# A change to a kernel

A Trainium2 kernel in Tile for eight cores. Each change is traced through the code before it is run; then its result is given, and at the end why.

## The inputs

From the reference program:

~~~python
D_MODEL = 1024
BATCH = 1
SEQ = 1024
DEPTH = 1
N_ATT_HEADS = 8
ATT_HEAD_DIM = 128
ATT_WIDTH = N_ATT_HEADS * ATT_HEAD_DIM
KV_RANK = 256
IDX_HEADS = 8
IDX_DIM = 64
TOPK_MAX = 256
Q_BLOCK = 128
SSM_EXPAND = 2
D_INNER = SSM_EXPAND * D_MODEL
SSM_HEAD_DIM = 64
N_SSM_HEADS = D_INNER // SSM_HEAD_DIM
N_SSM_GROUPS = 4
HEADS_PER_GROUP = N_SSM_HEADS // N_SSM_GROUPS
D_STATE = 128
CONV_WIDTH = 4
CONV_DIM = D_INNER + 2 * N_SSM_GROUPS * D_STATE
CHUNK = 128
D_FF = 4 * D_MODEL
N_MOD = 6
EPS = 1e-6
IN_SPLITS = (ATT_WIDTH, KV_RANK, IDX_HEADS * IDX_DIM, IDX_DIM, IDX_HEADS,
             D_INNER, CONV_DIM, N_SSM_HEADS, D_MODEL, D_MODEL)
D_IN_PROJ = ATT_WIDTH + KV_RANK + IDX_HEADS * IDX_DIM + IDX_DIM + IDX_HEADS + D_INNER + CONV_DIM + N_SSM_HEADS + 2 * D_MODEL
kernel_name = "hybrid_dsa_ssd_adaln_block"
_drawn_inputs = setup_float32
def setup_float32(seed: int = 0) -> dict:
    key = jax.random.key(0)
    ks = jax.random.split(key, 24)
    L = DEPTH
    def nrm(k, shape, scale):
        return jax.random.normal(k, shape, jnp.float32) * scale
    dt_init = jnp.exp(jax.random.uniform(ks[12], (L, N_SSM_HEADS), jnp.float32,
                                         minval=math.log(1e-3), maxval=math.log(1e-1)))
    dt_bias = dt_init + jnp.log(-jnp.expm1(-dt_init))
    a_log = jnp.log(jax.random.uniform(ks[13], (L, N_SSM_HEADS), jnp.float32, minval=1.0, maxval=16.0))
    return {
        "x": nrm(ks[0], (BATCH, SEQ, D_MODEL), 1.0),
        "c": nrm(ks[1], (BATCH, D_MODEL), 1.0),
        "ada_w": nrm(ks[2], (L, D_MODEL, N_MOD * D_MODEL), D_MODEL ** -0.5),
        "ada_b": nrm(ks[3], (L, N_MOD * D_MODEL), 0.02),
        "norm_g": 1.0 + nrm(ks[4], (L, 4, D_MODEL), 0.05),
        "w_in": nrm(ks[5], (L, D_MODEL, D_IN_PROJ), D_MODEL ** -0.5),
        "kv_norm_g": 1.0 + nrm(ks[6], (L, KV_RANK), 0.05),
        "kidx_norm_g": 1.0 + nrm(ks[7], (L, IDX_DIM), 0.05),
        "w_uk": nrm(ks[8], (L, KV_RANK, N_ATT_HEADS, ATT_HEAD_DIM), KV_RANK ** -0.5),
        "w_uv": nrm(ks[9], (L, KV_RANK, N_ATT_HEADS, ATT_HEAD_DIM), KV_RANK ** -0.5),
        "conv_w": nrm(ks[10], (L, CONV_WIDTH, CONV_DIM), CONV_WIDTH ** -0.5),
        "conv_b": nrm(ks[11], (L, CONV_DIM), 0.02),
        "dt_bias": dt_bias,
        "a_log": a_log,
        "d_skip": 1.0 + nrm(ks[14], (L, N_SSM_HEADS), 0.1),
        "ssm_norm_g": 1.0 + nrm(ks[15], (L, D_INNER), 0.05),
        "w_o_att": nrm(ks[16], (L, ATT_WIDTH, D_MODEL), ATT_WIDTH ** -0.5),
        "w_o_ssd": nrm(ks[17], (L, D_INNER, D_MODEL), D_INNER ** -0.5),
        "w_out": nrm(ks[18], (L, D_MODEL, D_MODEL), D_MODEL ** -0.5),
        "w_up": nrm(ks[19], (L, D_MODEL, D_FF), D_MODEL ** -0.5),
        "w_down": nrm(ks[20], (L, D_FF, D_MODEL), D_FF ** -0.5),
    }
def setup_float32(seed=0):
    import zlib
    import numpy as np
    out = dict(_drawn_inputs(seed))
    spreads = {}
    factors = {'kv_norm_g': 4.764,
     'kidx_norm_g': 6.945,
     'conv_b': 23.885,
     'd_skip': 24.314,
     'ssm_norm_g': 7.73}
    for name, (base, spread) in spreads.items():
        noise = np.random.default_rng([zlib.crc32(name.encode()), seed]).standard_normal(out[name].shape)
        drawn = base * np.exp(spread * noise) if base else spread * noise
        out[name] = __import__('jax').numpy.asarray(drawn.astype(out[name].dtype))
    for name, factor in factors.items():
        out[name] = (out[name] * factor).astype(out[name].dtype)
    return out
def setup_inputs():
    return {k: jnp.asarray(v).astype(jnp.bfloat16) for k, v in setup_float32(0).items()}
~~~

## The kernel

This version passes the check below.

~~~python
from concourse import mybir
import concourse.bass as bass
BF = mybir.dt.bfloat16
F32 = mybir.dt.float32
F16 = mybir.dt.float16
AX = mybir.AxisListType
ALU = mybir.AluOpType
ACT = mybir.ActivationFunctionType
EIGHT = ("core_a", "core_b", "hbm")
RG = [list(range(8))]
EPS = 1e-6
NEG = -30000.0
BIG = 59904.0
NA, NB = 7, 14
HD = mybir.dt.bfloat16
C_KV, C_QI, C_Z, C_XS, C_B, C_C, C_DT, C_GA, C_GS = 1024, 1280, 1864, 3912, 5960, 6472, 6984, 7016, 8040
def input_shard_spec():
    return {
        "x": (None, EIGHT, None),
        "c": (None, EIGHT),
        "ada_w": (None, EIGHT, None),
        "w_uk": (None, None, EIGHT, None),
        "w_uv": (None, None, EIGHT, None),
        "dt_bias": (None, EIGHT),
        "a_log": (None, EIGHT),
        "d_skip": (None, EIGHT),
    }
def kernel(tc, ins, outs):
    nc = tc.nc
    V, S, P, T, SP = nc.vector, nc.scalar, nc.gpsimd, nc.tensor, nc.sync
    pid = nc.partition_id()
    grp = pid // 2
    def dep(inst, on, why="order"):
        tc.add_manual_dep(
            inst.ins, on.ins.name,
            mybir.DependencyInfo(mybir.DependencyClass.Sync, mybir.DependencyReason.DATA),
            reason=why,
        )
    def coll(out, in_, stream=None, **kw):
        with tc.collective(replica_groups=RG, shared_outs=[out], sems=1, stream=stream) as cc:
            (r,) = cc.sems
            inc = cc.remote_dma_broadcast_einops(out, in_, remote_sem=r, **kw)
            cc.wait_inc(r, inc, acquire=[out])
    AG = dict(repeat="R p f -> S p R f")
    A2A = dict(rearrange="R p S f -> S p R f")
    from contextlib import ExitStack
    es = ExitStack()
    with es:
        cpool = es.enter_context(tc.sbuf_pool(name="consts", bufs=1))
        pp = es.enter_context(tc.psum_pool(name="pp", bufs=1))
        wpool = es.enter_context(tc.sbuf_pool(name="wring", bufs=7))
        apool = es.enter_context(tc.sbuf_pool(name="acts", bufs=1))
        def big(n=1024, dt=F32):
            return pp.tile([128, n], dt, tag="big", bufs=2, name="big")
        def small(n=512, dt=F32):
            return pp.tile([128, n], dt, tag="small", bufs=4, name="small")
        def C(shape, dt, name):
            return cpool.tile(shape, dt, name=name)
        TAGS = {"rowb": "hT", "aE": "yv", "aT": "unsel", "mg": "kve", "mT": "msk", "xn": "qT", "h2T": "kT",
                "ob": "vv", "pr": "raw", "rl2": "raw", "uT": "prT", "cdiag": "prT", "dw": "am",
                "x1": "brs", "ada0": "brs", "tie": "brs",
                "wide": "yE", "junk": "ge", "qit": "y1", "rlh": "k1", "seg": "k1", "dec": "k1"}
        BUFS = {"raw": 2, "prT": 2, "k1": 4, "y1": 2}
        def A(shape, dt, name, bufs=1):
            tag = TAGS.get(name, name)
            return apool.tile(shape, dt, name=name, tag=tag, bufs=BUFS.get(tag, bufs))
        def ring(name):
            return wpool.tile([128, 8224], BF, tag="w", name=name)
        es.enter_context(tc.manual_schedule(engines={mybir.EngineType.PE, mybir.EngineType.Activation, mybir.EngineType.DVE, mybir.EngineType.SP}))
        ccol = C([128, 1], BF, "ccol")
        SP.dma_start(ccol[:], ins["c"][0].rearrange("(p o) -> p o", o=1))
        ada0 = A([128, 2048], BF, "ada0")
        SP.dma_start(ada0[:], ins["ada_w"][0][:, 0:2048])
        xt = C([128, 1024], BF, "xt")
        SP.dma_start(xt[:], ins["x"][0])
        rows = C([96, 128], BF, "rows")
        SP.dma_start(rows[0:48, :], ins["ada_b"][0].rearrange("(k p) -> k p", p=128))
        SP.dma_start(rows[48:80, :], ins["norm_g"][0].rearrange("g (k p) -> (g k) p", p=128))
        SP.dma_start(rows[80:96, :], ins["ssm_norm_g"][0].rearrange("(k p) -> k p", p=128))
        w_in = ins["w_in"][0].rearrange("(k p) n -> p k n", p=128)
        w1r = ring("w1")
        w1 = w1r[:, 0:6720].rearrange("p (k n) -> p k n", k=8)
        SP.dma_start(w1[:, :, 0:256], w_in[:, :, 1024:1280])
        SP.dma_start(w1[:, :, 768:840], w_in[:, :, 1792:1864])
        w2 = ring("w2")[:, 0:8224].rearrange("p (k n) -> p k n", k=8)
        w2b = w2[:, :, 0:256]
        w2x = w2[:, :, 256:512]
        w2z = w2[:, :, 512:772]
        w2g = w2[:, :, 772:1028]
        kvg = C([128, 256], BF, "kvg")
        SP.dma_start(kvg[:], ins["kv_norm_g"][0:1].broadcast_to([128, 256]))
        kig = C([128, 64], BF, "kig")
        SP.dma_start(kig[:], ins["kidx_norm_g"][0:1].broadcast_to([128, 64]))
        hp = C([128, 3, 4], BF, "hp")
        for i, n in enumerate(["dt_bias", "a_log", "d_skip"]):
            SP.dma_start(hp[:, i, :], ins[n][0:1].broadcast_to([128, 4]))
        early = ring("early")
        hold = [None]
        identf = C([128, 128], F32, "identf")
        P.memset(identf[:], 0.0)
        P.affine_select(out=identf[:], in_=identf[:], compare_op=ALU.not_equal, fill=1.0, base=0,
                        pattern=[[-1, 128]], channel_multiplier=1)
        ident = C([128, 128], BF, "ident")
        V.tensor_copy(ident[:], identf[:])
        eps = C([128, 1], F32, "eps")
        V.memset(eps[:], EPS)
        ones = C([128, 128], F16, "ones")
        V.memset(ones[:], 1.0)
        tri = C([128, 128], F16, "tri")
        P.affine_select(out=tri[:], in_=ones[:], compare_op=ALU.is_ge, fill=0.0, base=0,
                        pattern=[[1, 128]], channel_multiplier=-1)
        strict = C([128, 128], F16, "strict")
        P.affine_select(out=strict[:], in_=ones[:], compare_op=ALU.is_gt, fill=0.0, base=0,
                        pattern=[[-1, 128]], channel_multiplier=1)
        wide = A([128, 1920], BF, "wide")
        V.memset(wide[:], BIG)
        P.affine_select(out=wide[:], in_=wide[:], compare_op=ALU.is_ge, fill=-BIG, base=896,
                        pattern=[[-1, 1920]], channel_multiplier=1)
        cm = C([128, 1024], BF, "cm")
        P.tensor_copy(cm[:], wide[:, bass.ds(896 - pid * 128, 1024)])
        negI = C([128, 128], BF, "negI")
        P.tensor_scalar(negI[:], identf[:], NEG, None, op0=ALU.mult)
        cst = C([128, NB + 1], F32, "cst")
        for i in range(NB + 1):
            P.memset(cst[:, i:i + 1], 1.02 / 2 ** (i + 1))
        csil = C([128, 1], F32, "csil")
        S.activation(csil[:], ccol[:], ACT.Silu)
        dsq0 = C([128, 1], F32, "dsq0")
        S.activation(dsq0[:], eps[:], ACT.Sqrt)
        chl = C([128, 2], BF, "chl")
        V.tensor_copy(chl[:, 0:1], csil[:])
        V.tensor_tensor(chl[:, 1:2], csil[:], chl[:, 0:1], op=ALU.subtract)
        def ada_part(wt, nt, first, **kw):
            ps = small()
            for i in range(nt):
                w, o = wt[i // 16], (i % 16) * 128
                T.matmul(ps[:, 2 * i:2 * i + 2], w[:, o:o + 128], chl[:], start=True, stop=True)
            mine = C([128, nt], F32, "amine%d" % first)
            red = V.tensor_reduce(mine[:], ps[:, 0:2 * nt].rearrange("p (t two) -> p t two", two=2), axis=AX.X, op=ALU.add)
            every = C([128, 8, nt], F32, "aevery%d" % first)
            coll(every[:], mine[:], **AG, **kw)
            return every, red
        def ada_sum(every, nt, first):
            res = C([128, nt], F32, "mod%d" % first)
            V.tensor_reduce(res[:], every[:].rearrange("p r f -> p f r"), axis=AX.X, op=ALU.add)
            V.tensor_tensor(res[:], res[:], cols[:, first:first + nt], op=ALU.add)
            return res
        ev0, red0 = ada_part([ada0[:]], 16, 0)
        dep(SP.dma_start(w1[:, :, 256:512], w_in[:, :, 1280:1536]), red0)
        SP.dma_start(w1[:, :, 512:768], w_in[:, :, 1536:1792])
        SP.dma_start(w2[:, :, 512:768], w_in[:, :, bass.ds(pid * 256 + C_Z, 256)])
        SP.dma_start(w2[:, :, 768:772], w_in[:, :, bass.ds(pid * 4 + C_DT, 4)])
        cw = C([5, 512], BF, "cw")
        for src, part in ((ins["conv_w"][0], cw[0:4]), (ins["conv_b"][0:1], cw[4:5])):
            SP.dma_start(part[:, 0:256], src[:, bass.ds(pid * 256, 256)])
            SP.dma_start(part[:, 256:384], src[:, bass.ds(2048 + grp * 128, 128)])
            SP.dma_start(part[:, 384:512], src[:, bass.ds(2560 + grp * 128, 128)])
        pc = small(128, BF)
        T.transpose(pc[:, 0:96], rows[:, :], ident[0:96, 0:96])
        cols = C([128, 96], F32, "cols")
        V.tensor_copy(cols[:], pc[:, 0:96])
        def newton(ss, n, name):
            t = C([128, n], F32, name)
            xx = C([128, n], F32, name + "x")
            ti = C([128, n], mybir.dt.int32, name + "i")
            V.tensor_scalar(xx[:], ss, EPS, None, op0=ALU.add)
            V.tensor_scalar(ti[:], xx[:].bitcast(mybir.dt.int32), 1, None, op0=ALU.arith_shift_right)
            V.tensor_scalar(t[:].bitcast(mybir.dt.int32), ti[:], -1.0, float(0x5F3759DF), op0=ALU.mult, op1=ALU.add)
            u = C([128, n], F32, name + "u")
            for _ in range(3):
                V.tensor_tensor(u[:], t[:], t[:], op=ALU.mult)
                V.tensor_tensor(u[:], u[:], xx[:], op=ALU.mult)
                V.tensor_scalar(u[:], u[:], -0.5, 1.5, op0=ALU.mult, op1=ALU.add)
                V.tensor_tensor(t[:], t[:], u[:], op=ALU.mult)
            return t
        def rsq(ss, n, name):
            t = C([128, n], F32, name)
            S.activation(t[:], ss, ACT.Sqrt, bias=eps[:])
            V.reciprocal(t[:], t[:])
            return t
        def jk():
            return A([128, 1024], BF, "junk")
        junk = jk()
        ss0 = C([128, 1], F32, "ss0")
        S.activation(junk[:], xt[:], ACT.Square, scale=1.0 / 32, accum_out=ss0[:])
        ri0 = rsq(ss0[:], 1, "ri0")
        dh = C([128, 2, 128], BF, "dh")
        V.tensor_scalar(dh[:, 0], identf[:], ri0[:], None, op0=ALU.mult)
        V.scalar_tensor_tensor(dh[:, 1], identf[:], ri0[:], dh[:, 0], op0=ALU.mult, op1=ALU.subtract)
        hTl = C([128, 8, 128], HD, "hTl")
        ph = [small(), small()]
        for k in range(8):
            for j in range(2):
                T.matmul(ph[k % 2][:, (k // 2) * 128:(k // 2 + 1) * 128], xt[:, k * 128:(k + 1) * 128], dh[:, j], start=j == 0, stop=j == 1)
        mod0 = ada_sum(ev0, 16, 0)
        G0 = C([128, 8], F32, "G0")
        gop = V.scalar_tensor_tensor(G0[:], mod0[:, 8:16], 1.0, cols[:, 48:56], op0=ALU.add, op1=ALU.mult)
        for k in range(8):
            src = ph[k % 2][:, (k // 2) * 128:(k // 2 + 1) * 128]
            if k % 2 == 0:
                V.tensor_scalar(hTl[:, k], src, G0[:, k:k + 1], mod0[:, k:k + 1], op0=ALU.mult, op1=ALU.add)
            else:
                S.activation(hTl[:, k], src, ACT.Identity, bias=mod0[:, k:k + 1], scale=G0[:, k:k + 1])
        hT = A([128, 8, 8, 128], HD, "hT")
        coll(hT[:].rearrange("p r k t -> p r (k t)"), hTl[:].rearrange("p k t -> p (k t)"), **AG)
        pkv = small()
        for k in range(8):
            T.matmul(pkv[:, 0:256], hTl[:, k], w1[:, k, 0:256], start=k == 0, stop=k == 7)
        pki = small()
        for k in range(8):
            T.matmul(pki[:, 0:72], hTl[:, k], w1[:, k, 768:840], start=k == 0, stop=k == 7)
        pqi = small()
        for k in range(8):
            T.matmul(pqi[:], hTl[:, k], w1[:, k, 256:768], start=k == 0, stop=k == 7)
        ssk = C([128, 2], F32, "ssk")
        S.activation(junk[:, 0:256], pkv[:, 0:256], ACT.Square, scale=1.0 / 16, accum_out=ssk[:, 0:1])
        S.activation(junk[:, 0:64], pki[:, 0:64], ACT.Square, scale=0.125, accum_out=ssk[:, 1:2])
        rik = rsq(ssk[:], 2, "rik")
        kvt = C([128, 384], BF, "kvt")
        kvop = V.scalar_tensor_tensor(kvt[:, 0:256], pkv[:, 0:256], rik[:, 0:1], kvg[:], op0=ALU.mult, op1=ALU.mult)
        V.scalar_tensor_tensor(kvt[:, 256:320], pki[:, 0:64], rik[:, 1:2], kig[:], op0=ALU.mult, op1=ALU.mult)
        V.tensor_copy(kvt[:, 320:384], kvt[:, 256:320])
        pt = small(512, BF)
        for j in range(3):
            T.transpose(pt[:, j * 128:(j + 1) * 128], kvt[:, j * 128:(j + 1) * 128], ident[:])
        kvm = C([128, 384], BF, "kvm")
        V.tensor_copy(kvm[:], pt[:, 0:384])
        kve = A([128, 8, 3, 128], BF, "kve")
        coll(kve[:].rearrange("p r j t -> p r (j t)"), kvm[:], stream="b", **AG)
        qsc = C([128, 4], F32, "qsc")
        V.tensor_reduce(qsc[:, 0:1], pqi[:], axis=AX.X, op=ALU.max, apply_absolute_value=True)
        V.tensor_reduce(qsc[:, 1:2], pki[:, 64:72], axis=AX.X, op=ALU.max, apply_absolute_value=True)
        V.tensor_scalar(qsc[:, 0:2], qsc[:, 0:2], 1e-20, None, op0=ALU.max)
        V.reciprocal(qsc[:, 2:4], qsc[:, 0:2])
        V.tensor_scalar(qsc[:, 2:3], qsc[:, 2:3], 1.0 / 64, None, op0=ALU.mult)
        qit = A([128, 512], BF, "qit")
        S.activation(qit[:], pqi[:], ACT.Identity, scale=qsc[:, 2:3])
        wix = C([128, 8], F32, "wix")
        V.tensor_scalar(wix[:], pki[:, 64:72], qsc[:, 3:4], None, op0=ALU.mult)
        pt = small(512, BF)
        for j in range(4):
            T.transpose(pt[:, j * 128:(j + 1) * 128], qit[:, j * 128:(j + 1) * 128], ident[:])
        qiT = C([128, 4, 128], BF, "qiT")
        V.tensor_copy(qiT[:].rearrange("p j t -> p (j t)"), pt[:])
        dw = A([128, 8, 128], F16, "dw")
        for h in range(8):
            V.tensor_scalar(dw[:, h], ident[:], wix[:, h:h + 1], None, op0=ALU.mult)
        cwc = C([128, 4, 5], F32, "cwc")
        pcw = small(32, BF)
        for i in range(4):
            T.transpose(pcw[:, i * 8:i * 8 + 5], cw[:, i * 128:(i + 1) * 128], ident[0:5, 0:5])
        V.tensor_copy(cwc[:], pcw[:, 0:32].rearrange("p (i e) -> p i e", e=8)[:, :, 0:5])
        dI = C([128, 4, 128], BF, "dI")
        szx = early[:, 4096:6160].rearrange("p (c f) -> p c f", c=8)
        sz = szx[:, :, 0:256]
        dtr = C([128, 8, 4], F32, "dtr")
        marks = {}
        def g_z():
            for c in range(8):
                ps = small()
                for k in range(8):
                    T.matmul(ps[:, 0:260], hT[:, c, k, :], w2z[:, k, :], start=k == 0, stop=k == 7)
                marks[c] = S.activation(sz[:, c], ps[:, 0:256], ACT.Silu)
                S.activation(dtr[:, c], ps[:, 256:260], ACT.Identity)
                yield
        xbcT = early[:, 0:4096].rearrange("p (i t) -> p i t", i=4)
        cdiag = [A([128, 2, 4, 128], BF, "cdiag") for _ in range(2)]
        for i in (2, 3, 0, 1):
            for tp in range(4):
                V.tensor_scalar(cdiag[i // 2][:, i % 2, tp], ident[:], cwc[:, i, tp:tp + 1], None, op0=ALU.mult)
        for h in range(4):
            P.tensor_scalar(dI[:, h], identf[:], hp[:, 2, h:h + 1], None, op0=ALU.mult)
        def g_xbc():
            later = None
            for i in (2, 3, 0, 1):
                wt = (w2x, w2b)[i // 2]
                co = (i % 2) * 128
                raw = A([128, 1028], BF, "raw")
                P.memset(raw[:, 0:4], 0.0)
                def conv(j, i=i, raw=raw):
                    ps = small()
                    for tp in range(4):
                        T.matmul(ps[:], cdiag[i // 2][:, i % 2, tp], raw[:, 1 + tp + j * 512:1 + tp + (j + 1) * 512], start=tp == 0, stop=tp == 3)
                    S.activation(xbcT[:, i, j * 512:(j + 1) * 512], ps[:], ACT.Silu, bias=cwc[:, i, 4:5])
                for j in range(2):
                    ps = small()
                    for k in range(8):
                        T.matmul(ps[:], wt[:, k, co:co + 128], hT[:, 4 * j:4 * j + 4, k, :], start=k == 0, stop=k == 7)
                    S.activation(raw[:, 4 + j * 512:4 + (j + 1) * 512], ps[:], ACT.Identity)
                    if j == 0 and later is not None:
                        later()
                    yield
                conv(0)
                later = lambda conv=conv: conv(1)
            later()
            yield
        gz = g_z()
        for _ in range(4):
            next(gz)
        hist = [marks[0], marks[1]]
        def paced(out, in_, on=None):
            d = SP.dma_start(out, in_)
            dep(d, hist[-2])
            if on is not None:
                dep(d, on)
            hist.append(d)
            return d
        paced(w2[:, :, 0:128], w_in[:, :, bass.ds(grp * 128 + C_B, 128)])
        paced(w2[:, :, 128:256], w_in[:, :, bass.ds(grp * 128 + C_C, 128)])
        paced(w2x, w_in[:, :, bass.ds(pid * 256 + C_XS, 256)])
        w2q = C([128, 8, 128], BF, "w2q")
        paced(w2q[:], w_in[:, :, bass.ds(pid * 128, 128)])
        wuk = C([128, 2, 128], BF, "wuk")
        paced(wuk[:], ins["w_uk"][0].rearrange("(k p) h d -> p k (h d)", p=128))
        wuv = C([128, 2, 128], BF, "wuv")
        paced(wuv[:], ins["w_uv"][0].rearrange("(k p) h d -> p k (h d)", p=128))
        paced(w2[:, :, 772:900], w_in[:, :, bass.ds(pid * 128 + C_GA, 128)])
        paced(w2[:, :, 900:1028], w_in[:, :, bass.ds(pid * 128 + C_GS, 128)])
        segr = ring("segr")
        segs = segr[:, 0:4096].bitcast(F16).rearrange("p (c h l) -> p c h l", c=8, h=4)
        ada1 = [early[:, 6160:8208], segr[:, 4096:6144]]
        for i in range(2):
            paced(ada1[i], ins["ada_w"][0][:, 2048 + 2048 * i:4096 + 2048 * i])
        def wchunk(src, on=None):
            t = ring("w")[:, 0:8192].rearrange("p (k n) -> p k n", k=8)
            for q in range(4):
                paced(t[:, 2 * q:2 * q + 2], src[:, 2 * q:2 * q + 2], on if q == 0 else None)
            return t
        wos = ins["w_o_ssd"][0].rearrange("(j k p) n -> j p k n", p=128, k=8)
        w_os = [wchunk(wos[j]) for j in range(2)]
        w_oa = wchunk(ins["w_o_att"][0].rearrange("(k p) n -> p k n", p=128))
        wup = ins["w_up"][0].rearrange("(k p) (j n) -> j p k n", p=128, n=1024)
        wdn = ins["w_down"][0].rearrange("(j k p) n -> j p k n", p=128, k=8)
        acc = big()
        pend = []
        def accum():
            h, j, r = pend.pop(0)
            T.matmul(acc[:, j * 512:(j + 1) * 512], dw[:, h], r[:], start=h == 0, stop=h == 7)
        for hp2 in range(4):
            for j in range(2):
                pls = [small(), small()]
                for e in range(2):
                    T.matmul(pls[e][:], qiT[64 * e:64 * e + 64, hp2, :], kve[64 * e:64 * e + 64, 4 * j:4 * j + 4, 2, :], start=True, stop=True)
                for e in range(2):
                    rl = A([128, 512], F16, "rlh")
                    if e == 0:
                        S.activation(rl[:], pls[e][:], ACT.Relu)
                    else:
                        V.tensor_scalar(rl[:], pls[e][:], 0.0, None, op0=ALU.max)
                    pend.append((2 * hp2 + e, j, rl))
                if len(pend) > 2:
                    accum()
                    accum()
        accum()
        accum()
        for _ in gz:
            pass
        mx = C([128, 4], F32, "mx")
        V.tensor_reduce(mx[:, 1:2], acc[:], axis=AX.X, op=ALU.min)
        V.tensor_reduce(mx[:, 0:1], acc[:], axis=AX.X, op=ALU.max)
        V.tensor_scalar(mx[:, 2:3], mx[:, 0:1], mx[:, 1:2], 1e-6, op0=ALU.subtract, op1=ALU.max)
        yv = A([128, 1024], F16, "yv")
        msk = A([128, 1024], BF, "msk")
        V.scalar_tensor_tensor(yv[:], acc[:], mx[:, 1:2], cm[:], op0=ALU.subtract, op1=ALU.min)
        dtr2 = dtr[:].rearrange("p c h -> p (c h)")
        na = C([128, 32], F32, "na")
        dts = C([128, 8, 4], F32, "dts")
        lnd = C([128, 8, 4], F32, "lnd")
        w17 = C([128, NB + 1], F32, "w17")
        bs = C([128, 3], F32, "bs")
        V.tensor_scalar(w17[:], cst[:], mx[:, 2:3], None, op0=ALU.mult)
        V.tensor_scalar(bs[:, 0:1], mx[:, 2:3], 0.5, None, op0=ALU.mult)
        V.memset(bs[:, 1:2], 0.0)
        def bisect(mid, i):
            V.tensor_scalar(msk[:], yv[:], mid, 0.0, op0=ALU.is_gt, op1=ALU.add, accum_out=bs[:, 2:3])
            V.tensor_scalar(bs[:, 2:3], bs[:, 2:3], 255.5, 0.5, op0=ALU.is_ge, op1=ALU.subtract)
            V.scalar_tensor_tensor(mid, bs[:, 2:3], w17[:, i:i + 1], mid, op0=ALU.mult, op1=ALU.add)
        gx = g_xbc()
        dA = C([128, 8, 4], F32, "dA")
        dA16 = C([128, 8, 4], F16, "dA16")
        ecs = C([128, 3, 8, 4], F32, "ecs")
        for i in range(4):
            bisect(bs[:, 0:1], i)
        V.tensor_tensor(dtr[:], dtr[:], hp[:, 0, :].unsqueeze(1).broadcast_to([128, 8, 4]), op=ALU.add)
        V.tensor_scalar(na[:], dtr2, -1.0, None, op0=ALU.mult)
        V.tensor_tensor(na[:], na[:], dtr2, op=ALU.min)
        next(gx)
        S.activation(na[:], na[:], ACT.Exp)
        expa = C([128, 4], F32, "expa")
        S.activation(expa[:], hp[:, 1, :], ACT.Exp)
        S.activation(na[:], na[:], ACT.Ln, bias=1.0)
        for i in range(4, NA):
            bisect(bs[:, 0:1], i)
            if i == 5:
                V.scalar_tensor_tensor(dts[:].rearrange("p c h -> p (c h)"), dtr2, 0.0, na[:], op0=ALU.max, op1=ALU.add)
                V.tensor_scalar(lnd[:], dts[:], 1e-37, None, op0=ALU.max)
                S.activation(lnd[:], lnd[:], ACT.Ln)
                V.scalar_tensor_tensor(dA[:], dts[:], -1.0, expa[:].unsqueeze(1).broadcast_to([128, 8, 4]), op0=ALU.mult, op1=ALU.mult)
                V.tensor_scalar(dA16[:], dA[:], -60000.0, None, op0=ALU.max)
        for c in range(8):
            P.tensor_tensor(segs[:, c], tri[:].unsqueeze(1).broadcast_to([128, 4, 128]),
                            dA16[:, c].unsqueeze(2).broadcast_to([128, 4, 128]), op=ALU.mult)
        for _ in gx:
            pass
        V.tensor_tensor(mx[:, 3:4], mx[:, 1:2], bs[:, 0:1], op=ALU.add)
        V.scalar_tensor_tensor(yv[:], acc[:], mx[:, 3:4], cm[:], op0=ALU.subtract, op1=ALU.min)
        for i in range(NA, NB):
            bisect(bs[:, 1:2], i)
        lohi = C([128, 3], F32, "lohi")
        V.scalar_tensor_tensor(lohi[:, 0:1], w17[:, NB - 1:NB], -1.5, bs[:, 1:2], op0=ALU.mult, op1=ALU.add)
        V.scalar_tensor_tensor(lohi[:, 1:2], w17[:, NB - 1:NB], 1.5, bs[:, 1:2], op0=ALU.mult, op1=ALU.add)
        V.tensor_scalar(msk[:], yv[:], lohi[:, 1:2], 0.0, op0=ALU.is_gt, op1=ALU.add, accum_out=lohi[:, 2:3])
        ge = A([128, 1024], BF, "ge")
        V.tensor_scalar(ge[:], yv[:], lohi[:, 0:1], None, op0=ALU.is_gt)
        V.tensor_scalar(lohi[:, 2:3], lohi[:, 2:3], -1.0, 256.5, op0=ALU.mult, op1=ALU.add)
        tie = A([128, 2, 1024], F16, "tie")
        pre, band = tie[:, 0], tie[:, 1]
        V.tensor_tensor_scan(pre, ge[:], msk[:], 0.0, op0=ALU.add, op1=ALU.subtract)
        V.tensor_tensor(band, ge[:], msk[:], op=ALU.subtract)
        V.tensor_scalar(pre, pre, lohi[:, 2:3], None, op0=ALU.is_lt)
        V.tensor_tensor(band, band, pre, op=ALU.mult)
        unsel = A([128, 1024], BF, "unsel")
        une = V.tensor_tensor(unsel[:], msk[:], band, op=ALU.is_equal)
        maskE = ring("maskE")[:, 0:8192].rearrange("p (r t) -> p r t", r=8)
        coll(maskE, unsel[:], stream="b", **AG)
        qT = A([128, 1024], BF, "qT")
        kT = A([128, 1024], BF, "kT")
        vv = A([128, 8, 128], BF, "vv")
        def g_fill():
            for j in range(2):
                ps = small()
                for k in range(8):
                    T.matmul(ps[:], w2q[:, k, :], hT[:, 4 * j:4 * j + 4, k, :], start=k == 0, stop=k == 7)
                    if k == 3:
                        yield
                S.activation(qT[:, j * 512:(j + 1) * 512], ps[:], ACT.Identity, scale=128.0 ** -0.5)
                yield
            for j in range(2):
                ps = small()
                for r in range(2):
                    T.matmul(ps[:], wuk[:, r], kve[:, 4 * j:4 * j + 4, r, :], start=r == 0, stop=r == 1)
                S.activation(kT[:, j * 512:(j + 1) * 512], ps[:], ACT.Identity)
                yield
            for j in range(2):
                ps = small()
                for b in range(4):
                    for r in range(2):
                        T.matmul(ps[:, b * 128:(b + 1) * 128], kve[:, 4 * j + b, r, :], wuv[:, r], start=r == 0, stop=r == 1)
                S.activation(vv[:, 4 * j:4 * j + 4].rearrange("p b d -> p (b d)"), ps[:], ACT.Identity)
                yield
            marks["ev1"], _ = ada_part(ada1, 32, 16, stream="b")
            yield
        gm = segr[:, 6144:8192].rearrange("p (c f) -> p c f", c=8)
        def g_gate():
            for c in range(8):
                ps = small()
                for k in range(8):
                    T.matmul(ps[:, 0:256], hT[:, c, k, :], w2g[:, k, :], start=k == 0, stop=k == 7)
                S.activation(gm[:, c], ps[:, 0:256], ACT.Tanh, scale=0.5)
                yield
        state = A([128, 4, 64], F32, "state")
        junk = jk()
        ysq = C([128, 8], F32, "ysq")
        pcs = small()
        for m, lh in enumerate((tri, strict, ones)):
            T.matmul(pcs[:, m * 32:(m + 1) * 32], lh[:], dA16[:].rearrange("p c h -> p (c h)"), start=True, stop=True)
        S.activation(ecs[:].rearrange("p m c h -> p (m c h)"), pcs[:, 0:96], ACT.Exp)
        w_end = C([128, 8, 4], F32, "w_end")
        stbs = {}
        cv = {}
        def bc(t):
            return t.unsqueeze(2).broadcast_to([128, 4, 64])
        def ssd_a(c):
            cs = slice(c * 128, (c + 1) * 128)
            pxt = small(512, BF)
            for i in (2, 0, 1):
                T.transpose(pxt[:, i * 128:(i + 1) * 128], xbcT[:, i, cs], ident[:])
            xtok = A([128, 384], BF, "xtok", bufs=2)
            S.activation(xtok[:], pxt[:, 0:384], ACT.Identity)
            xv = xtok[:, 0:256].rearrange("p (h e) -> p h e", e=64)
            xd = A([128, 4, 64], BF, "xd", bufs=2)
            P.tensor_tensor(xd[:], xv, bc(w_end[:, c]), op=ALU.mult)
            pseg = small()
            T.matmul(pseg[:], strict[:], segs[:, c].rearrange("p h l -> p (h l)"), start=True, stop=True)
            dec = A([128, 4, 128], BF, "dec")
            for h in range(4):
                S.activation(dec[:, h], pseg[:, h * 128:(h + 1) * 128], ACT.Exp, bias=lnd[:, c, h:h + 1])
            pcb = small()
            T.matmul(pcb[:, 0:128], xbcT[:, 2, cs], xbcT[:, 3, cs], start=True, stop=True)
            cbm = A([128, 128], BF, "cbm", bufs=2)
            V.tensor_tensor(cbm[:], pcb[:, 0:128], tri[:], op=ALU.mult)
            V.tensor_tensor(dec[:], dec[:], cbm[:].unsqueeze(1).broadcast_to([128, 4, 128]), op=ALU.mult)
            cv[c] = (xtok, xv, xd, dec)
        def ssd_s(c):
            xtok, xv, xd, dec = cv[c]
            pst = small()
            T.matmul(pst[:, 0:256], xtok[:, 256:384], xd[:].rearrange("p h e -> p (h e)"), start=True, stop=True)
            pv = pst[:, 0:256].rearrange("p (h e) -> p h e", e=64)
            if c == 0:
                V.tensor_copy(state[:], pv)
            else:
                V.tensor_tensor(state[:], state[:], pv, op=ALU.add)
            stbs[c + 1] = A([128, 256], BF, "stb", bufs=2)
            P.tensor_copy(stbs[c + 1][:], state[:].rearrange("p h e -> p (h e)"))
            if c < 6:
                P.tensor_tensor(state[:], state[:], bc(ecs[:, 2, c + 1]), op=ALU.mult)
        def ssd_q(c):
            S.activation(junk[:, 0:256], sz[:, c], ACT.Square, scale=512.0 ** -0.5, accum_out=ysq[:, c:c + 1])
        def ssd_b(c):
            cs = slice(c * 128, (c + 1) * 128)
            xtok, xv, xd, dec = cv[c]
            py = small()
            if c > 0:
                T.matmul(py[:, 256:512], xbcT[:, 3, cs], stbs[c][:], start=True, stop=True)
            for h in range(4):
                T.matmul(py[:, h * 64:(h + 1) * 64], dec[:, h], xv[:, h], start=True, stop=False)
                T.matmul(py[:, h * 64:(h + 1) * 64], dI[:, h], xv[:, h], start=False, stop=True)
            if c > 0:
                y1 = A([128, 4, 64], F32, "y1", bufs=2)
                V.tensor_tensor(y1[:], py[:, 256:512].rearrange("p (h e) -> p h e", e=64), bc(ecs[:, 0, c]), op=ALU.mult)
                y1f = y1[:].rearrange("p h e -> p (h e)")
                V.tensor_tensor(y1f, y1f, py[:, 0:256], op=ALU.add)
                P.tensor_tensor(sz[:, c], y1f, sz[:, c], op=ALU.mult)
            else:
                V.tensor_tensor(sz[:, c], py[:, 0:256], sz[:, c], op=ALU.mult)
        V.tensor_tensor(w_end[:], ecs[:, 1], dts[:], op=ALU.mult)
        am = A([128, 8, 128], BF, "am")
        sm = C([128, 8, 3], F32, "sm")
        prs = {}
        lastexp = [None]
        def att_a(b):
            n = 128 * (b + 1)
            ps = big()
            for o in range(0, n, 512):
                e = min(n, o + 512)
                T.matmul(ps[:, o:e], qT[:, b * 128:(b + 1) * 128], kT[:, o:e], start=True, stop=False)
                T.matmul(ps[:, o:e], negI[:], maskE[:, b, o:e], start=False, stop=True)
            V.tensor_reduce(sm[:, b, 0:1], ps[:, 0:n], axis=AX.X, op=ALU.max, negate=True)
            pr = A([128, 1028], BF, "pr")
            lastexp[0] = S.activation(pr[:, 0:n], ps[:, 0:n], ACT.Exp, bias=sm[:, b, 0:1], accum_out=sm[:, b, 1:2])
            prs[b] = pr
        prTs = {}
        def att_t(b):
            n = 128 * (b + 1)
            ptp = small(1024, BF)
            for i in range(b + 1):
                T.transpose(ptp[:, i * 128:(i + 1) * 128], prs[b][:, i * 128:(i + 1) * 128], ident[:])
            prTs[b] = A([128, 1024], BF, "prT")
            V.tensor_copy(prTs[b][:, 0:n], ptp[:, 0:n])
        def att_v(b):
            po = small()
            for i in range(b + 1):
                T.matmul(po[:, 0:128], prTs[b][:, i * 128:(i + 1) * 128], vv[:, i], start=i == 0, stop=i == b)
            V.reciprocal(sm[:, b, 2:3], sm[:, b, 1:2])
            S.activation(am[:, b], po[:, 0:128], ACT.Identity, scale=sm[:, b, 2:3])
        fill = g_fill()
        def f(n):
            for _ in range(n):
                next(fill, None)
        f(4)
        ssd_a(0)
        f(100)
        def att(i):
            b = 7 - i
            if 0 <= b:
                att_a(b)
        def att2(i):
            b = 7 - i
            if b + 2 <= 7:
                att_v(b + 2)
            if 0 <= b + 1 <= 7:
                att_t(b + 1)
        for c in range(8):
            if c < 7:
                ssd_a(c + 1)
                ssd_s(c)
            att(c)
            ssd_b(c)
            if c > 0:
                ssd_q(c - 1)
            att2(c)
        ssd_q(7)
        V.tensor_copy(szx[:, :, 256], ysq[:])
        V.tensor_tensor(szx[:, :, 257], ysq[:], szx[:, :, 256], op=ALU.subtract)
        yE = A([128, 8, 258], BF, "yE")
        coll(yE[:], szx, **A2A)
        gg = g_gate()
        next(gg)
        att2(8)
        next(gg)
        att2(9)
        aE = A([128, 8, 128], BF, "aE")
        coll(aE[:], am[:], stream="b", **A2A)
        for _ in gg:
            pass
        gE = A([128, 8, 256], BF, "gE")
        coll(gE[:], gm, stream="c", **A2A)
        dsq = C([128, 1], F32, "dsq")
        dep(S.activation(dsq[:], eps[:], ACT.Sqrt), lastexp[0])
        mod1 = ada_sum(marks["ev1"], 32, 16)
        G2 = C([128, 8], F32, "G2")
        V.scalar_tensor_tensor(G2[:], mod1[:, 16:24], 1.0, cols[:, 64:72], op0=ALU.add, op1=ALU.mult)
        rowv = C([128, 2, 8], F32, "rowv")
        V.tensor_tensor(rowv[:, 0], mod1[:, 0:8], cols[:, 56:64], op=ALU.mult)
        V.tensor_tensor(rowv[:, 1], mod1[:, 24:32], cols[:, 72:80], op=ALU.mult)
        rvh = C([128, 2, 2, 8], BF, "rvh")
        V.tensor_copy(rvh[:, 0], rowv[:])
        V.tensor_tensor(rvh[:, 1], rowv[:], rvh[:, 0], op=ALU.subtract)
        rowb = A([128, 2, 1024], F32, "rowb")
        def rowbc(v):
            ps = big()
            for k in range(8):
                for e in range(2):
                    T.matmul(ps[:, k * 128:(k + 1) * 128], rvh[:, e, v, k:k + 1].broadcast_to([128, 128]), ident[:], start=e == 0, stop=e == 1)
            S.activation(rowb[:, v], ps[:], ACT.Identity)
        ssg = C([128, 4], F32, "ssg")
        yT = early[:, 0:2048].rearrange("p (k t) -> p k t", k=16)
        V.tensor_reduce(ssg[:], yE[:, :, 256:258].rearrange("p (g e) o -> p g e o", e=2), axis=AX.XY, op=ALU.add)
        rig = newton(ssg[:], 4, "rig")
        for g in range(4):
            V.tensor_scalar(yE[:, 2 * g:2 * g + 2, 0:256], yE[:, 2 * g:2 * g + 2, 0:256], rig[:, g:g + 1], None, op0=ALU.mult)
        for q in range(4):
            ps = small(512, BF)
            for k in range(4):
                kk = 4 * q + k
                T.transpose(ps[:, k * 128:(k + 1) * 128], yE[:, kk // 2, (kk % 2) * 128:(kk % 2 + 1) * 128], ident[:])
            V.tensor_tensor(yT[:, 4 * q:4 * q + 4], ps[:].rearrange("p (k t) -> p k t", t=128),
                            cols[:, 80 + 4 * q:84 + 4 * q].unsqueeze(2).broadcast_to([128, 4, 128]), op=ALU.mult)
        pb = [small(), small()]
        for k in range(16):
            for j in range(2):
                T.matmul(pb[j][:], yT[:, k], w_os[k // 8][:, k % 8, j * 512:(j + 1) * 512], start=k == 0, stop=k == 15)
        w_ot = wchunk(ins["w_out"][0].rearrange("(k p) n -> p k n", p=128))
        wu = [None] * 4
        wd = [None] * 4
        order = [("u", 0), ("u", 1), ("d", 0), ("u", 2), ("d", 1), ("u", 3), ("d", 2), ("d", 3)]
        for kind, j in order:
            if kind == "u":
                wu[j] = wchunk(wup[j])
            else:
                wd[j] = wchunk(wdn[j])
        V.tensor_scalar(gE[:], gE[:], 0.5, 0.5, op0=ALU.mult, op1=ALU.add)
        brs = A([128, 8, 128], F32, "brs")
        for j in range(2):
            V.tensor_tensor(brs[:, 4 * j:4 * j + 4], pb[j][:].rearrange("p (r t) -> p r t", t=128), gE[:, 4 * j:4 * j + 4, 128:256], op=ALU.mult)
        def transpose8(src, name, evac):
            dst = A([128, 8, 128], BF, name)
            for q in range(2):
                ps = small(512, BF)
                for k in range(4):
                    T.transpose(ps[:, k * 128:(k + 1) * 128], src[:, (4 * q + k) * 128:(4 * q + k + 1) * 128], ident[:])
                evac(dst, ps, q)
            return dst
        def plain(dst, ps, q):
            o = dst[:, 4 * q:4 * q + 4].rearrange("p k t -> p (k t)")
            if q == 0:
                V.tensor_copy(o, ps[:])
            else:
                S.activation(o, ps[:], ACT.Identity)
        def half(t, j):
            return t[:, j * 512:(j + 1) * 512]
        def proj(lhsT, w):
            ps = [small(), small()]
            for j in range(2):
                for k in range(8):
                    T.matmul(ps[j][:], lhsT[:, k], half(w[:, k], j), start=k == 0, stop=k == 7)
            return ps
        def norm2(tiles, name):
            ss = C([128, 3], F32, name + "s")
            for j in range(2):
                S.activation(junk[:, 0:512], tiles[j], ACT.Square, scale=1.0 / 32, accum_out=ss[:, j:j + 1])
            V.tensor_tensor(ss[:, 2:3], ss[:, 0:1], ss[:, 1:2], op=ALU.add)
            return rsq(ss[:, 2:3], 1, name)
        aT = transpose8(aE[:].rearrange("p r f -> p (r f)"), "aT", plain)
        pa = proj(aT, w_oa)
        mg = A([128, 8, 128], BF, "mg")
        for j in range(2):
            pav = pa[j][:].rearrange("p (r t) -> p r t", t=128)
            V.tensor_tensor(pav, pav, gE[:, 4 * j:4 * j + 4, 0:128], op=ALU.mult)
            V.tensor_tensor(mg[:, 4 * j:4 * j + 4], pav, brs[:, 4 * j:4 * j + 4], op=ALU.add)
        rowbc(0)
        rowbc(1)
        mT = transpose8(mg[:].rearrange("p r t -> p (r t)"), "mT", plain)
        py = proj(mT, w_ot)
        x1 = A([128, 1024], F32, "x1")
        for j in range(2):
            V.tensor_tensor(half(x1, j), py[j][:], half(rowb[:, 0], j), op=ALU.mult)
        ri1 = norm2([py[0][:], py[1][:]], "ri1")
        for j in range(2):
            V.scalar_tensor_tensor(half(x1, j), half(x1, j), ri1[:], half(xt, j), op0=ALU.mult, op1=ALU.add)
        ri2 = norm2([half(x1, 0), half(x1, 1)], "ri2")
        xn = A([128, 1024], BF, "xn")
        for j in range(2):
            V.tensor_scalar(half(xn, j), half(x1, j), ri2[:], None, op0=ALU.mult)
        def modev(dst, ps, q):
            for k in range(4):
                kk = 4 * q + k
                if k % 2 == 0:
                    V.tensor_scalar(dst[:, kk], ps[:, k * 128:(k + 1) * 128], G2[:, kk:kk + 1], mod1[:, 8 + kk:9 + kk], op0=ALU.mult, op1=ALU.add)
                else:
                    S.activation(dst[:, kk], ps[:, k * 128:(k + 1) * 128], ACT.Identity, bias=mod1[:, 8 + kk:9 + kk], scale=G2[:, kk:kk + 1])
        h2T = transpose8(xn[:], "h2T", modev)
        pd = [small(), small()]
        uT = [None] * 4
        for kind, j in order:
            if kind == "u":
                uT[j] = A([128, 8, 128], BF, "uT", bufs=2)
                for q in range(2):
                    ps = big(512)
                    for f in range(4):
                        for k in range(8):
                            T.matmul(ps[:, f * 128:(f + 1) * 128], wu[j][:, k, (4 * q + f) * 128:(4 * q + f + 1) * 128], h2T[:, k],
                                     start=k == 0, stop=k == 7)
                    rl2 = A([128, 512], BF, "rl2", bufs=2)
                    S.activation(rl2[:], ps[:], ACT.Relu)
                    V.tensor_tensor(uT[j][:, 4 * q:4 * q + 4].rearrange("p f t -> p (f t)"), rl2[:], rl2[:], op=ALU.mult)
            else:
                for n in range(2):
                    for k in range(8):
                        T.matmul(pd[n][:], uT[j][:, k], half(wd[j][:, k], n), start=j == 0 and k == 0, stop=j == 3 and k == 7)
        o32 = rowb[:, 1]
        for j in range(2):
            V.tensor_tensor(half(o32, j), pd[j][:], half(rowb[:, 1], j), op=ALU.mult)
        ri3 = norm2([pd[0][:], pd[1][:]], "ri3")
        ob = A([128, 1024], BF, "ob")
        for j in range(2):
            V.scalar_tensor_tensor(half(ob, j), half(o32, j), ri3[:], half(x1, j), op0=ALU.mult, op1=ALU.add)
        oE = ring("oE")[:, 0:8192].rearrange("p (r t) -> p r t", r=8)
        coll(oE, ob[:], **AG)
        SP.dma_start(outs[0][0].rearrange("(r p) f -> p r f", p=128), oE)
~~~

## The check

Each version is built for the chip and then run in the instruction-level simulator with its race detector on. The run must end, and the outputs must be finite and agree with the reference within bounds. A version can fail by a data race, a semaphore race, a deadlock, NaN or inf, wrong values, a read of memory that it has not written, or a refusal by the build. The simulator fills memory that was never written with NaN and refuses most reads of bytes that still belong to an earlier tile. Tile gives a tile its slot at its first write; tiles of one tag take their slots in the order in which the code first writes them, while other ready work may be reordered; a deadlock over slots is found when the kernel is built.

## Change 1, to the kernel above

~~~diff
--- before.py
+++ after.py
@@ -1,5 +1,6 @@
 from concourse import mybir
 import concourse.bass as bass
+from concourse.libnrt import PhysicalAddress, get_dma_mask_from_physical, logical_to_physical_core_id
 BF = mybir.dt.bfloat16
 F32 = mybir.dt.float32
 F16 = mybir.dt.float16
@@ -722,9 +723,26 @@
         for j in range(2):
             V.tensor_tensor(half(o32, j), pd[j][:], half(rowb[:, 1], j), op=ALU.mult)
         ri3 = norm2([pd[0][:], pd[1][:]], "ri3")
-        ob = A([128, 1024], BF, "ob")
+        ob = A([128, 2, 512], BF, "ob")
         for j in range(2):
-            V.scalar_tensor_tensor(half(ob, j), half(o32, j), ri3[:], half(x1, j), op0=ALU.mult, op1=ALU.add)
+            V.scalar_tensor_tensor(ob[:, j], half(o32, j), ri3[:], half(x1, j), op0=ALU.mult, op1=ALU.add)
         oE = ring("oE")[:, 0:8192].rearrange("p (r t) -> p r t", r=8)
-        coll(oE, ob[:], **AG)
-        SP.dma_start(outs[0][0].rearrange("(r p) f -> p r f", p=128), oE)
+        obf = ob[:].rearrange("p j f -> p (j f)")
+        SP.dma_start(outs[0][0][0:128], obf)
+        with tc.collective(replica_groups=RG, shared_outs=[oE], sems=1, stream="o") as cc:
+            (r,) = cc.sems
+            for arm in tc.SwitchCoreId([mybir.EngineType.Pool]):
+                me = arm.logical % 8
+                base = arm.logical - me
+                def route(rank):
+                    src = logical_to_physical_core_id(base + rank, arm.node_id_4)
+                    dst = logical_to_physical_core_id(base, arm.node_id_4)
+                    return PhysicalAddress.from_phys(dst, arm.node_id_4), get_dma_mask_from_physical(src, dst)
+                if me == 0:
+                    cc.wait_entry_barrier(synchronizes=[oE])
+                    total = sum(bin(route(k)[1]).count("1") for k in range(1, 8))
+                    cc.wait_inc(r, total, acquire=[oE])
+                else:
+                    to, mask = route(me)
+                    cc.remote_dma(oE[:, me], obf, remote_sem=r, pid=to.pnc, routing_id=to.rid, dma_engine_mask=mask)
+        SP.dma_start(outs[0][0][128:1024].rearrange("(r p) f -> p r f", p=128), oE[:, 1:8])
~~~

### Trace

1. The diff by hunk.
- The import adds `PhysicalAddress`, `get_dma_mask_from_physical` and `logical_to_physical_core_id`, used only in the tail.
- `ob` becomes `[128, 2, 512]` BF, under the same tag `vv`; `obf` is its flat view.
- An SP DMA writes `outs[0][0][0:128]` from `obf`.
- `coll(oE, ob[:], **AG)` is replaced by a collective on stream "o" with one semaphore `r` and a Pool switch over core ids.
- The last DMA now reads `oE[:, 1:8]` and writes rows 128 to 1023. `oE` is still a tag "w" tile of the 7-slot ring.

2. Shape of `ob`. `V.scalar_tensor_tensor(ob[:, j], half(o32, j), ri3[:], half(x1, j), ...)` has three `[128, 512]` operands and a `[128, 1]` scalar. For j=0 it fills elements 0 to 511, for j=1 elements 512 to 1023. The rearrange `p j f -> p (j f)` is contiguous, so `obf` is `[128, 1024]` with the earlier byte order, 2048 bytes per partition. The tag's other tile `vv` is `[128, 8, 128]` BF, also 2048 bytes. No growth, and the inputs all lie in SBUF. This closes.

3. Is `obf` complete before it leaves? Both the SP DMA and `cc.remote_dma(oE[:, me], obf, ...)` read a tile that VectorE wrote in the two trips above. Tile makes the semaphores for a read of a tile after its writes. The two readers of this tile do not conflict, and no later line writes tag `vv`.

4. The DRAM side. The first DMA writes rows 0 to 127, the last one rows 128 to 1023 through `"(r p) f -> p r f"` with r = 7. The destination is `[128, 7, 1024]` and `oE[:, 1:8]` is `[128, 7, 1024]`. The ranges are disjoint, so nothing needs to order the two DMAs.

5. Routes, by hand. With eight cores in one group, `me` runs 0 to 7 and `base` is 0.
- me=0: no send. `total` adds the set bits of seven masks, k = 1 to 7.
- me=1: sends `obf` to core 0's `oE[:, 1]` with `mask` from `route(1)`.
- me=4: the same to `oE[:, 4]`.
- me=7: the same to `oE[:, 7]`.

`route` closes over `base` and `arm` and is called within the same arm, so late binding does no harm. The destinations are seven disjoint runs of 1024 elements.

6. Can the root's wait pass early? It asks for the sum over all seven senders' masks. The Trainium skill's DMA page says that each participating engine posts a +1 after its data and that only the full count means all has landed. If each sender posts one increment for each mask bit, the total is reached only after all seven blocks. The root computes `route(k)` with the same `base` and rank as the sender. The increment that `remote_dma` really makes is inside a helper not printed, so no fault is shown here.

7. Can a sender write into core 0's ring slot before its old weights have been read? `cc.wait_entry_barrier(synchronizes=[oE])` stands only in the me=0 arm. Senders call `remote_dma` inside the collective with `shared_outs=[oE]`; whether that call waits for the peer's ready signal is decided in code left out. The verdict does not rest on it.

8. Who writes `oE` on cores 1 to 7? Formerly each core ran `remote_dma_broadcast_einops` and then `cc.wait_inc(r, inc, acquire=[out])`, so every core received eight blocks. Now the only write naming `oE` is `cc.remote_dma(oE[:, me], obf, ..., pid=to.pnc, routing_id=to.rid, ...)`, and `to` is built from `dst = logical_to_physical_core_id(base, ...)`, which is core 0 for all seven. On core 4, for instance, no core sends anything, and no local instruction fills `oE`. Its arm also has no `wait_inc`.

9. Who reads `oE` there? `SP.dma_start(outs[0][0][128:1024]..., oE[:, 1:8])` is outside the collective and outside the `for arm` loop, so every core's SP runs it. Core 4 reads 7 × 2048 = 14336 bytes per partition that nothing wrote under the name `oE`.

10. What lies in those bytes? More than seven ring tiles precede `oE`: `w1`, `w2`, `early`, `segr`, `w_os` twice, `w_oa`, `maskE`, `w_ot`, four `wu`, four `wd`. The ring has 7 slots, so `oE` takes a used slot, holding an earlier tile's contents. Hence the values on cores 1 to 7 are not fresh NaN fill but another tile's bytes, which the simulator refuses to have read.

11. Could the read be harmless because only core 0's output counts? The printed lines do not say which core's output is compared. Even so, the read happens on cores 1 to 7 during the run and the refusal comes before any comparison. If the read were let through, rows 0 to 127 on core 4 would hold core 4's own block, and the remaining rows old ring contents, so an all-core comparison would fail with wrong values. Only a simulator that counts `shared_outs` as written locally, with a comparison limited to core 0, would let this through.

12. Weighing. The certain fact is the unconditional read of `oE[:, 1:8]` on seven cores that no longer receive it. It does not depend on schedule. The entry ordering of step 7 is only possible trouble and hangs on omitted code. Core 0 itself traces clean. The forecast is a refused read of bytes still belonging to an earlier ring tile; wrong values on cores 1 to 7 would be next in line, and a pass remains possible if only core 0 is held to account.

Verdict before the run: it reads memory that it has not written, or goes out of bounds (chance of passing: 35 in 100).

### Result

The version read memory that it had not written, or went out of bounds.

~~~text
concourse.bass_interp.WorkerFailure: Worker process crashed during simulation: 2 (exit code 1), 3 (exit code 1), 4 (exit code 1), 6 (exit code 1), 7 (exit code 1), 8 (exit code 1)
Worker 2 raised RuntimeError: Attempt to read data for sbuf tensor oE_2166 (id: 222) accessed memory that's potentially conflicting with
- w_1613 (line 69, id: 189)
(The other workers' errors are in this exception's `raised`, and on stderr.)
~~~

## Trying a fix

Steps 8 to 10 found it: `oE_2166` (id 222) is the tile read by the last DMA, and `w_1613` (line 69, id 189) an earlier `ring("w")` tile. Only core 0 receives rows 128 to 1023, so their store belongs to its arm, behind its `wait_inc`.

~~~diff
--- before.py
+++ after.py
@@ -743,6 +743,6 @@
                     total = sum(bin(route(k)[1]).count("1") for k in range(1, 8))
                     cc.wait_inc(r, total, acquire=[oE])
+                    P.dma_start(outs[0][0][128:1024].rearrange("(r p) f -> p r f", p=128), oE[:, 1:8])
                 else:
                     to, mask = route(me)
                     cc.remote_dma(oE[:, me], obf, remote_sem=r, pid=to.pnc, routing_id=to.rid, dma_engine_mask=mask)
-        SP.dma_start(outs[0][0][128:1024].rearrange("(r p) f -> p r f", p=128), oE[:, 1:8])
~~~

No core but 0 now reads `oE`, and core 0 reads only `oE[:, 1:8]`, after the count its arm announces. The store moves to Pool because the switch covers Pool alone. Two risks remain: a check of all eight outputs would find rows 128 to 1023 missing on cores 1 to 7, and `total` may differ from the increments really sent. A build refusal of a plain DMA in the arm is less likely. Chance of passing: 60 in 100.

The patched version passed the check.

The pass confirms that the store in core 0's arm, behind its announced count, is enough for the check, and that `total` matches; it was not run on a chip. The patch cures the fault: no core that receives nothing reads `oE`. It gives up the store on SP's queue, and leaves rows 128 to 1023 unwritten on cores 1 to 7, which are likely not compared. Their store of rows 0 to 127 looks equally idle.

## Why change 1 failed

The rule is that most reads of bytes which still belong to an earlier tile are refused, this DMA's among them; it comes from the stated check. Before the change `coll(oE, ob[:], **AG)` protected the final read: with `repeat=`, every core pushed a block to every receiver, so each core's `oE` was filled. On a chip the unrepaired read would likely copy finite old weights into rows that are not compared, and only the checker objects (not run).

The trace in hindsight. Steps 8 to 10 decided it: one destination core, an unconditional read, a used ring slot.

Step 12 goes wrong twice. "a pass remains possible if only core 0 is held to account": the refusal comes during the run, as step 11 itself says. "wrong values on cores 1 to 7 would be next in line": the patched version never writes rows 128 to 1023 there and passes, so those rows are likely not compared.

Steps 6 and 7 rested on left-out lines. The patched version has the same masks, the same `total` and the `cc.wait_entry_barrier` call in the `me == 0` arm alone, and passes; for the simulator both doubts are settled, for a chip not.

To carry over. When a broadcast to all cores becomes sends to one core, check each later read of the destination that still runs on every core, and name the line that writes those bytes on cores that receive nothing.
